# A change to a kernel

A Trainium2 kernel in raw Bass. Each change is traced through the code before it is run; then its result is given, and at the end why.

## The inputs

From the reference program:

~~~python
D_MODEL = 1024
BATCH = 1
SEQ = 256
DEPTH = 1
A_HEADS = 8
A_HEAD_DIM = 64
A_WIDTH = A_HEADS * A_HEAD_DIM
IDX_HEADS = 4
IDX_DIM = 64
TOPK_MAX = 256
B_HEADS = 8
B_NOPE_DIM = 64
B_ROPE_DIM = 32
B_QK_DIM = B_NOPE_DIM + B_ROPE_DIM
B_V_DIM = 64
B_WIDTH = B_HEADS * B_V_DIM
Q_LORA = 256
KV_LORA = 128
ROPE_THETA = 10000.0
REL_BUCKETS = 32
REL_MAX_DIST = 128
N_BRANCHES = 2
D_FF = 4 * D_MODEL
Q_BLOCK = 128
EPS = 1e-6
NEG_INF = -1e30
IN_SIZES = (A_WIDTH, A_HEAD_DIM, A_HEAD_DIM, IDX_HEADS * IDX_DIM, IDX_DIM, IDX_HEADS,
            Q_LORA, KV_LORA, B_ROPE_DIM, N_BRANCHES * D_MODEL)
D_IN = sum(IN_SIZES)
DEPTH_2 = 2
N_MIXERS = 2
N_HEADS = 16
HEAD_DIM = 64
ATTN_WIDTH = N_HEADS * HEAD_DIM
A_KV_HEADS = 2
A_WINDOW = 128
B_KV_HEADS = 2
CMP_BLOCK = 32
CMP_STRIDE = 16
CMP_HIDDEN = 256
SEL_BLOCK = 64
SEL_TOPK = 16
SEL_LOCAL = 2
B_WINDOW = 512
REL_MAX_DIST_2 = 1024
D_FF_2 = -(-(8 * D_MODEL) // (3 * 256)) * 256
BLOCK_Q = 128
SEL_QCHUNK = 64
RMS_EPS = 1e-6
def setup_inputs(seed=0):
    out = dict(first_inputs(seed))
    for name, value in second_inputs(seed + 1).items():
        if name != "x":
            out[name + "_2"] = value
    return out
def setup_inputs(seed=0):
    import zlib
    import numpy as np
    out = dict(_drawn_inputs(seed))
    spreads = {}
    factors = {'b_gate': 8.0,
     'q_latent_norm_g': 8.0,
     'kv_latent_norm_g': 8.0,
     'mlp_norm_g': 3.018,
     'attn_norm_2': 3.616,
     'a_b_qkv_2': 4.778,
     'a_sinks_2': 4.181,
     'b_cmp_pos_2': 4.162}
    for name, (base, spread) in spreads.items():
        noise = np.random.default_rng([zlib.crc32(name.encode()), seed]).standard_normal(out[name].shape)
        drawn = base * np.exp(spread * noise) if base else spread * noise
        out[name] = jnp.asarray(drawn.astype(out[name].dtype))
    for name, factor in factors.items():
        out[name] = (out[name] * factor).astype(out[name].dtype)
    return out
~~~

## The kernel

This version passes the check below. Parts that the changes do not touch are left out, as marked.

~~~python
import math
from contextlib import ExitStack
import numpy as np
import concourse.bass as bass
from concourse import mybir
from concourse.alu_op_type import AluOpType as ALU
F32 = mybir.dt.float32
F32R = mybir.dt.float32r
BF16 = mybir.dt.bfloat16
I32 = mybir.dt.int32
ACT = mybir.ActivationFunctionType
AX = mybir.AxisListType
# ... lines 13 to 25 left out
NC = (T - 32) // 16 + 1
# ... lines 27 to 80 left out
def weight_slots():
# ... lines 82 to 130 left out
    for layer in range(2):
        if layer == 1:
# ... lines 133 to 135 left out
            begin("cmp")
# ... lines 137 to 161 left out
def build_program(nc, A, out):
    ctx = ExitStack()
    with ctx:
# ... lines 165 to 198 left out
        biasC = sb("biasC", [P, NT, NC, 16])
# ... lines 200 to 210 left out
        ckh = sb("ckh", [P, 2, NC], F32R)
        ckl = sb("ckl", [P, 2, NC], F32R)
# ... lines 213 to 246 left out
        xch = sb("xch", [P, 2, 16 * 2 * NC], F32R, where=s4)
        xcl = sb("xcl", [P, 2, 16 * 2 * NC], F32R, where=s4)
# ... lines 249 to 291 left out
        c_hid = area(work, 13184, 2, 2, 2 * NC)
        c_v = area(work, 13334, 2, HD)
        gate48 = area(work, 13462, NT, 48)
        c_tmp = area(work, 21888, 3, 4 * 2 * NC)
        y_out = area(work, 0, NT, D)
        xc_raw = area(work, 18304, 2, 16 * 2 * NC)
        rope_tmp = area(work, 16768, 4, MH * MR // 2)
        psum = [ctx.enter_context(nc.psum_tensor(f"bank{i}", [P, 512], F32)) for i in range(8)]
# ... lines 300 to 365 left out
        v_free = sem("ffn_pair_done")
        sq_step = sem("relu_times_root")
        glu_seq = sem("glu_order")
        cx_hi = sem("compressor_in_hi")
        cx_done = sem("compressor_in_done")
        cg = sem("gelu_steps")
        x_pos = sem("compressor_positions_added")
        g48_e = sem("branch_gates_exp_done")
        cg_in = sem("gelu_argument_ready")
        cg_e = sem("gelu_exp_done")
        tab_in = sem("shifted_table_loaded")
        thr_in = sem("thresholds_loaded")
        norm_done_c = sem("latents_normalised")
        stored = sem("out_stored")
        ST = {k: v[1] for k, v in STAGE.items()}
        SL = {k: v[0] for k, v in STAGE.items()}
        N_VEC, N_CONST, N_LATE = 12, 9, 7
        block = ctx.enter_context(nc.Block())
        def tile_view(ring, n):
            _, kc, _, _, width = TILES[n]
            return ring[n % HL][:, 0:kc * width].rearrange("p (k n) -> p k n", k=kc)
        def raw_view(n):
            s, kc, pitch, c0, width = TILES[n]
            return raw[s % RAW][:, 0:kc * pitch].rearrange("p (k n) -> p k n", k=kc)[:, :, c0:c0 + width]
        last_tile = {}
        for n, t in enumerate(TILES):
            last_tile[t[0]] = n
        def head(buf, h):
            return buf[HD * (h % 2):HD * (h % 2) + HD, h // 2, :]
        UNITS = []
        for t in range(NT):
            UNITS.append(dict(name="mla", t=t, nk=P * (t + 1), scale=MQ ** -0.5, y=4,
                              q=lambda h, t=t: mq[0:MQ, h, P * t:P * t + P],
                              k=lambda h, t=t: mk[0:MQ, h, 0:P * (t + 1)],
                              v=lambda h, c: mv[:, c, h, :],
                              bias=lambda h, t=t: causal[t][:, :]))
        for t in range(NT):
            UNITS.append(dict(name="dsa", t=t, nk=P * (t + 1), scale=HD ** -0.5, y=0,
                              q=lambda h, t=t: head(aq, h)[:, P * t:P * t + P],
                              k=lambda h, t=t: ak[HD * (h % 2):HD * (h % 2) + HD, 0:P * (t + 1)],
                              v=lambda h, c: av[:, c, :],
                              bias=lambda h, t=t: bias1[t][:, h, :]))
        for g in range(2):
            for t in range(NT):
                UNITS.append(dict(name="swa", t=t, nk=P * (t + 1), scale=HD ** -0.5, y=4 * g, sink=g,
                                  q=lambda h, t=t, g=g: qs[:, 8 * g + h, P * t:P * t + P],
                                  k=lambda h, t=t, g=g: (kh[:, 0, g, 0:P * (t + 1)], kl[:, 0, g, 0:P * (t + 1)]),
                                  v=lambda h, c, g=g: v2[:, 0, c, HD * g:HD * g + HD],
                                  bias=lambda h, t=t, g=g: bias2[:, 8 * g + h, P * (1 - t):T]))
        for g in range(2):
            for w in range(2):
                for t in range(NT):
                    u = dict(name=("slc", "win")[w], t=t, nk=P * (t + 1), scale=HD ** -0.5, branch=1 + w, g=g,
                             q=lambda h, t=t, g=g: qs[:, 8 * g + h, P * t:P * t + P],
                             k=lambda h, t=t, g=g, w=w: (kh[:, w, g, 0:P * (t + 1)], kl[:, w, g, 0:P * (t + 1)]),
                             v=lambda h, c, g=g, w=w: v2[:, w, c, HD * g:HD * g + HD],
                             bias=lambda h, t=t, g=g: bias2[:, 8 * g + h, P * (1 - t):T])
                    u["first"] = w == 0
                    UNITS.append(u)
        for g in range(2):
# ... lines 426 to 432 stand in the diff
        FIRST_UNIT = {"one": 0, "swa": 4, "nsa": 8}
# ... lines 434 to 441 stand in the diff
                return s_full(u, k)[:, :, NC * UNITS[u]["g"]:NC * UNITS[u]["g"] + NC]
            return s_full(u, k)
        def t_out(u, k):
            C, rows = (UNITS[u]["nk"] + P - 1) // P, min(P, UNITS[u]["nk"])
            return psum[T_BANK + k % 2][0:rows, 0:2 * C * P].rearrange("p (j c q) -> p j c q", j=2, c=C)
        EVA = (["ak", "iq0", "tables0", "tables1", "biasC", "iq1", "ik", "cq0", "cq1", "ckv", "krT", "aq0", "aq1", "aq2", "aq3",
                "uq00", "uq01", "uq10", "uq11", "qT0", "qT1", "qT2", "qT3"]
               + ["svT", "vslcT", "g48T", "vwinT", "kcmp", "vcmp", "craw0", "craw1", "chid", "xo0", "xo2"])
        EVD = ["cols", "oh_up", "av", "iw", "kr", "ukv00", "ukv01", "ukv10", "ukv11", "kT0", "kT1", "kT2", "kT3",
               "sq0", "sq1", "sq2", "sq3", "sk", "sq4", "sv", "sq5", "sq6", "sq7",
               "nq0", "nq1", "nq2", "nq3", "kslc", "kwin", "vslc", "nq4", "vwin", "g48", "nq5", "nq6", "nq7",
               "ck", "cv", "xo1", "xo3"]
        ev = {n: (ev_act, i + 1) for i, n in enumerate(EVA)} | {n: (ev_dve, i + 1) for i, n in enumerate(EVD)}
        NORM = {}
        for i, n in enumerate(["attn", "mlp", "mid", "attn2_0", "ffn2_0", "attn2_1", "ffn2_1", "final"]):
            NORM[n] = i
        PAIR = {n: i for i, n in enumerate(n for n in NORM if n != "mid")}
        SUM_OF = {"mlp": "out", "mid": "ff2", "ffn2_0": "wo0", "attn2_1": "down0", "ffn2_1": "wo1", "final": "down1"}
        SUMMED = list(SUM_OF)
        SQ_AT, _n = {}, 0
        BY_POOL = {name: 4 if name in ("ffn2_0", "ffn2_1") else 7 for name in SUMMED}
        for name in NORM:
            SQ_AT[name] = _n
            _n += KC - BY_POOL[name] if name in SUMMED else 4
        SUM_AT, _n = {}, 0
        for name in SUMMED:
            SUM_AT[name] = _n
            _n += BY_POOL[name] + 1
        VARW = [(n, {"cq": 256, "ckv": 128}.get(n, D)) for n in
                ["attn", "cq", "ckv", "mlp", "mid", "attn2_0", "ffn2_0", "attn2_1", "ffn2_1", "final"]]
        LATE = {"mlp": "out", "ffn2_0": "wo0", "ffn2_1": "wo1"}
        LATE_OF = {v: k for k, v in LATE.items()}
        H_AT, ND_AT, _n, _m = {}, {}, 0, 0
        for name in PAIR:
            H_AT[name], ND_AT[name] = _n, _m
            _n += 8 if name in LATE else 4
            _m += 0 if name in LATE else 4
        FF_NORM = {"ff1": "mlp", "gu0": "ffn2_0", "gu1": "ffn2_1"}
        NORM_G = {"attn": COL["attn_norm_g"], "mlp": COL["mlp_norm_g"], "attn2_0": COL["attn_norm_2"],
                  "ffn2_0": COL["ffn_norm_2"], "attn2_1": COL["attn_norm_2"] + 8, "ffn2_1": COL["ffn_norm_2"] + 8}
        LAST_HALF = {"out": 0, "wo0": KC, "wo1": KC}
        RES = {"out": 1, "ff2": 2, "mid": 3, "wo0": 4, "down0": 5, "wo1": 6, "down1": 7}
        CHUNK0 = {"ff1": 0, "gu0": FF1 // P, "gu1": FF1 // P + FF2 // P}
        GLU0 = {"gu0": 3, "gu1": 3 + 3 * (FF2 // P)}
        LOOP = {"ff1": (8, 3, 1, 1024), "ff2": (8, 3, 1, 256), "gu0": (8, 5, 0, 512), "gu1": (8, 5, 0, 512),
                "down0": (4, 3, 1, 256), "down1": (4, 3, 1, 256)}
        def norm_var_bank(i):
            return 2 + i % 2
        def x_ready(pe_or, name, fc):
            pe_or.wait_ge(x_done, 8 * RES[name] + fc + 1)
        fills = [0] * 8
        filled = {}
        @block.tensor
        def _(pe):
            released = {}
            def open_bank(b, reader):
                if b in released:
                    pe.wait_ge(*released[b])
                released[b] = reader
            def close_bank(mm, name, b):
# ... lines 502 to 589 left out
            for j in range(2):
# ... lines 591 to 593 left out
                if j == 0:
# ... lines 595 to 604 left out
                    for t in range(NT):
                        for c in range(NC):
                            at = P * t - 16 * c + 225
                            for i in range(3):
                                mm = pe.matmul(psum[4][:, 16 * (NC * t + c):16 * (NC * t + c) + 16],
# ... lines 610 to 619 left out
            for t in range(NT):
                nk = P * (t + 1)
                for e in range(2):
                    b = 4 + 2 * t + e
                    open_bank(b, (relu_idx, 2 * t + e + 1))
                    for j in range(2):
                        mm = pe.matmul(psum[b][:, nk * j:nk * j + nk], iq[64 * e:64 * e + 64, j, P * t:P * t + P],
                                       ik[64 * e:64 * e + 64, 0:nk], start=True, stop=True)
# ... lines 628 to 695 left out
            def scores(u):
                U = UNITS[u]
                for k in range(4):
                    open_bank(S_BANK + k, (s_seen, 4 * u + k + 1))
# ... lines 700 to 706 left out
                    close_bank(mm, f"S{u}{k}", S_BANK + k)
            def transposes(u, groups=(0, 1, 2, 3)):
                U = UNITS[u]
                rows = min(P, U["nk"])
                for k in groups:
                    pe.wait_ge(p_ready, 4 * u + k + 1)
                    open_bank(T_BANK + k % 2, (pt_ready, 4 * u + k + 1))
                    o = t_out(u, k)
                    for j in range(2):
                        for c in range(o.shape[2]):
                            h = PAIRS[k] + 2 * j
                            mm = pe.transpose(o[:, j, c, :], s_buf[u % 2][:, h, rows * c:rows * c + rows], ident[:, :])
                    close_bank(mm, f"T{u}{k}", T_BANK + k % 2)
            def values(u):
                U = UNITS[u]
                rows, C = min(P, U["nk"]), (U["nk"] + P - 1) // P
# ... lines 723 to 731 left out
            def rows_to_columns(u):
                i = Y_UNITS.index(u)
                if "branch" in UNITS[u]:
# ... lines 735 to 737 left out
                src = y_acc[UNITS[u]["g"]][UNITS[u]["t"]] if "branch" in UNITS[u] else y_tok
# ... lines 739 to 832 left out
            for layer in range(2):
# ... lines 834 to 885 left out
                else:
# ... lines 887 to 913 left out
                    def compressor(i):
                        kv, j = i // 4, i % 4
                        m = ST["cmp"] + i
# ... lines 917 to 920 left out
                        wh, wl = tile_view(w_hi, m), tile_view(w_lo, m)
                        for k in range(4):
                            jp = 4 * j + k
                            at = slice(2 * NC * jp, 2 * NC * (jp + 1))
                            mm = mm3(half(0)[0:2 * NC, :], xch[:, kv, at], xcl[:, kv, at],
                                     wh[:, k, :], wl[:, k, :], jp == 0, jp == 15)
                        mm.then_inc(tiles_done, 1)
                    transposes(10, (0, 1))
                    pe.wait_ge(*ev["nq7"])
                    scores(12)
                    transposes(10, (2, 3))
                    pe.wait_ge(*ev["vwin"])
                    values(10)
                    projected(14, 0, "vcmp")
                    transposes(11, (0, 1))
                    scores(13)
                    transposes(11, (2, 3))
                    values(11)
                    for i in range(3):
                        compressor(i)
                    transposes(12, (0, 1))
                    compressor(3)
                    transposes(12, (2, 3))
                    scores(14)
                    values(12)
                    compressor(4)
                    transposes(13, (0, 1))
                    compressor(5)
                    transposes(13, (2, 3))
                    scores(15)
                    values(13)
                    compressor(6)
                    compressor(7)
                    transposes(14, (0, 1))
                    pe.wait_ge(*ev["craw1"])
                    open_bank(0, ev["chid"])
                    for kv in range(2):
                        for f in range(2):
                            at = 2 * NC * (2 * kv + f)
                            mm = pe.transpose(psum[0][:, at:at + 2 * NC], craw[0:2 * NC, kv, P * f:P * f + P],
                                              ident[0:2 * NC, 0:2 * NC])
                    close_bank(mm, "chid", 0)
                    transposes(14, (2, 3))
                    values(14)
                    transposes(15, (0, 1))
                    pe.wait_ge(cg, 1)
                    pe.wait_ge(late_in, 16 * N_LATE)
                    open_bank(0, ev["ck"])
                    for f in range(2):
                        mm = pe.matmul(half(0)[0:HD, 0:2 * NC], cw2[:, 0, f, :], c_hid[:, 0, f, :], start=(f == 0), stop=(f == 1))
                    close_bank(mm, "ck", 0)
                    open_bank(2, ev["cv"])
                    for g in range(2):
                        for f in range(2):
                            mm = pe.matmul(half(2)[0:NC, HD * g:HD * g + HD], c_hid[:, 1, f, NC * g:NC * g + NC],
                                           cw2[:, 1, f, :], start=(f == 0), stop=(f == 1))
                    close_bank(mm, "cv", 2)
                    transposes(15, (2, 3))
                    values(15)
# ... lines 980 to 991 stand in the diff
                    rows_to_columns(17)
                    transposes(18, (2, 3))
                    values(18)
                    first_half(0, 2)
                    transposes(19, (0, 1))
                    first_half(1, 3)
                    rows_to_columns(18)
                    transposes(19, (2, 3))
                    first_half(2, 4)
                    values(19)
                    for fc in range(3, 7):
                        first_half(fc, 2 + fc % 3)
                    rows_to_columns(19)
                    first_half(7, 3)
                square_projection(f"wo{layer}", yh, yl, lambda k: (y_done, 8 + 4 * layer))
                main_variance(f"ffn2_{layer}")
                for b in range(2):
                    pe.wait_ge(*released[b])
                name = f"gu{layer}"
                stage_loop(name, lambda i, n0, more: up_tiles(i, n0, more, name))
                up_tiles(5, ST[name] + 40, 0, name, 4)
                name = f"down{layer}"
                stage_loop(name, lambda i, n0, more: down_tiles(i, n0, more, name))
                for b in range(2):
                    released[b] = (x_done, 8 * RES[name] + 7 + b)
            main_variance("final")
            for b in (0, 2, 1, 3):
                pe.wait_ge(norm_done, ND_AT["final"] + 2 + 2 * (b % 2))
                open_bank(4 + b, ev[f"xo{b}"])
                for k in range(4):
                    mm = pe.transpose(psum[4 + b][:, P * k:P * k + P],
                                      bigc[:, 4 * (b % 2) + k, P * (b // 2):P * (b // 2) + P], ident[:, :])
                close_bank(mm, f"xo{b}", 4 + b)
        @block.scalar
        def _(act):
            ordered = [0]
            next_hi = [0]
            def step(ins):
                ordered[0] += 1
                ins.then_inc(act_seq, 1)
            def settled():
                act.wait_ge(act_seq, ordered[0])
            def split_high(n, turn=0, more=0):
                slot = TILES[n][0]
                act.wait_ge(raw_full[slot % RAW], 32 * (slot // RAW + 1) + turn)
                if n >= HL:
                    act.wait_ge(tiles_done, n - HL + 1 + more)
                act.activation(tile_view(w_hi, n), raw_view(n), ACT.Copy).then_inc(hi_done, 1)
            def prefetch(n):
                while next_hi[0] <= min(n, len(TILES) - 1):
                    split_high(next_hi[0])
                    next_hi[0] += 1
            def tile(n):
                prefetch(n + 3)
                act.wait_ge(tiles_done, n + 1)
            def half(b, j=0):
                return psum[b][:, T * j:T * j + T]
            act.dma_start(ident[:, :], A["c_ident"]).then_inc(ident_in, 16)
            loads = [(rows_b[:, :], A["b_cmp_pos_2"][0].rearrange("v (j a) d -> (v j) (a d)", a=2))]
# ... lines 1051 to 1105 left out
            for j in range(2):
                tile(n + 1 + j)
                act.activation(iq[:, j, :], half(5 + j), ACT.Copy).then_inc(ev_act, 1)
                if j == 0:
# ... lines 1110 to 1113 left out
                    act.activation(biasC[:, :, :, :], psum[4][:, 0:NT * NC * 16].rearrange("p (t c h) -> p t c h", t=NT, c=NC),
# ... lines 1115 to 1121 left out
            for t in range(NT):
                nk = P * (t + 1)
                for e in range(2):
                    act.wait_ge(*filled[f"dots{t}{e}"])
                    act.activation(relu_d[t][:, e:e + 3:2, :],
                                   psum[4 + 2 * t + e][:, 0:2 * nk].rearrange("p (j s) -> p j s", j=2),
# ... lines 1128 to 1184 left out
            def exps(u, k):
                U = UNITS[u]
                act.wait_ge(s_seen, 4 * u + k + 1)
                for j in range(2):
                    h = PAIRS[k] + 2 * j
                    s = s_buf[u % 2][:, h, 0:U["nk"]]
# ... lines 1191 to 1196 left out
            def take_transposed(u, k):
                if k == 0 and u:
                    act.wait_ge(*filled[f"V{u - 1}"])
                act.wait_ge(*filled[f"T{u}{k}"])
                o = t_out(u, k)
                h = PAIRS[k]
                act.activation(PT[0:o.shape[0], h:h + 3:2, 0:o.shape[2], :], o, ACT.Copy).then_inc(pt_ready, 1)
# ... lines 1204 to 1221 left out
            def take_columns(u):
                U = UNITS[u]
# ... lines 1224 to 1247 left out
            def up_tiles(i, n0, turn, more, name, count=8):
                for j in range(count):
# ... lines 1250 to 1266 left out
                    act.activation(hidh[:, bass.ds(local, 1), :], v_buf[:, (j if name == "ff1" else j // 2) % 2, :].unsqueeze(1),
# ... lines 1268 to 1292 left out
            for layer in range(2):
# ... lines 1294 to 1362 left out
                else:
                    for j in range(4):
                        query_high(n + j, j, j % 2)
                    def keys_high(m, w, b):
                        tile(m)
                        for g in range(2):
                            both_halves(lambda o: kh[o, w, g, :], psum[b][HD * g:HD * g + HD, 0:T]).then_inc(q_hi, 1)
                    def compressor_rows(m, kv):
                        tile(m)
                        for g in range(2):
                            for a in range(2):
                                src = psum[0][HD * g:HD * g + HD, a:a + 1]
                                src = bass.AP(tensor=src.tensor, offset=src.offset, ap=[src.ap[0], [2, 16], [16, NC]])
                                dst = xc_raw[HD * a:HD * a + HD, kv, :].rearrange("p (j g c) -> p j g c", j=16, g=2)
                                ins = act.activation(dst[:, :, g, :], src, ACT.Copy)
                        ins.then_inc(ev_act, 1)
                    def compressor_high(kv):
                        act.wait_ge(x_pos, kv + 1)
                        act.activation(xch[:, kv, :], xc_raw[:, kv, :], ACT.Copy).then_inc(cx_hi, 1)
                    def compressed_rows(kv):
                        act.wait_ge(tiles_done, ST["cmp"] + 4 * kv + 4)
                        act.activation(craw[0:2 * NC, kv, :], half(0)[0:2 * NC, :], ACT.Copy).then_inc(ev_act, 1)
                    def exps_behind(u, *groups):
                        for k in groups:
                            exps(u, k)
                    keys_high(n + 4, 0, 6)
                    tile(n + 5)
                    act.activation(vT[:, 0, :], psum[7][:, 0:T], ACT.Copy).then_inc(ev_act, 1)
                    tile(n + 6)
                    act.activation(vT[0:48, 2, :], psum[0][0:48, 0:T], ACT.Copy).then_inc(ev_act, 1)
                    keys_high(n + 7, 1, 1)
                    tile(n + 8)
                    act.activation(vT[:, 1, :], psum[0][:, 0:T], ACT.Copy).then_inc(ev_act, 1)
                    exps_behind(8, 0, 1)
                    query_high(n + 9, 4, 0)
                    exps_behind(8, 2, 3)
                    act.wait_ge(*filled["g48"])
                    act.activation(gate48[:, :, :], psum[1][:, 0:96].rearrange("p (t n) -> p t n", t=NT), ACT.Exp,
                                   scale=-1.0).then_inc(g48_e, 1)
                    take_transposed(8, 0)
                    take_transposed(8, 1)
                    exps_behind(9, 0)
                    query_high(n + 10, 5, 0)
                    take_transposed(8, 2)
                    take_transposed(8, 3)
                    exps_behind(9, 1, 2)
                    query_high(n + 11, 6, 0)
                    exps_behind(9, 3)
                    take_transposed(9, 0)
                    take_transposed(9, 1)
                    exps_behind(10, 0)
                    query_high(n + 12, 7, 0)
                    take_transposed(9, 2)
                    take_transposed(9, 3)
                    exps_behind(10, 1, 2, 3)
                    compressor_rows(n + 13, 0)
                    take_transposed(10, 0)
                    take_transposed(10, 1)
                    exps_behind(11, 0)
                    take_transposed(10, 2)
                    take_transposed(10, 3)
                    exps_behind(11, 1)
# ... lines 1425 to 1433 stand in the diff
                    exps_behind(12, 1, 2)
                    compressor_high(1)
                    exps_behind(12, 3)
                    prefetch(n + 20)
                    take_transposed(12, 0)
                    take_transposed(12, 1)
                    prefetch(n + 21)
                    exps_behind(13, 0)
                    take_transposed(12, 2)
                    take_transposed(12, 3)
                    compressed_rows(0)
                    prefetch(n + 22)
                    exps_behind(13, 1, 2, 3)
                    prefetch(n + 23)
                    take_transposed(13, 0)
                    take_transposed(13, 1)
                    exps_behind(14, 0)
                    take_transposed(13, 2)
                    take_transposed(13, 3)
                    exps_behind(14, 1, 2, 3)
                    prefetch(n + 24)
                    compressed_rows(1)
                    take_transposed(14, 0)
                    take_transposed(14, 1)
                    act.wait_ge(*filled["chid"])
                    act.activation(c_hid[:, :, :, :], psum[0][:, 0:8 * NC].rearrange("p (v f c) -> p v f c", v=2, f=2),
                                   ACT.Copy).then_inc(ev_act, 1)
                    exps_behind(15, 0)
                    take_transposed(14, 2)
                    take_transposed(14, 3)
# ... lines 1464 to 1470 stand in the diff
                    for i in range(2):
                        ins = act.activation(ckh[HD * i:HD * i + HD, :, :], half(0)[0:HD, 0:2 * NC].rearrange("p (g c) -> p g c", g=2),
                                             ACT.Copy)
                    ins.then_inc(q_hi, 1)
# ... lines 1475 to 1487 stand in the diff
                    take_columns(17)
                    take_transposed(18, 2)
                    take_transposed(18, 3)
                    exps_behind(19, 1, 2, 3)
                    prefetch(ST["wo1"] + 4)
                    take_transposed(19, 0)
                    take_transposed(19, 1)
                    prefetch(ST["wo1"] + 5)
                    take_columns(18)
                    take_transposed(19, 2)
                    take_transposed(19, 3)
                    prefetch(ST["wo1"] + 10)
                    take_columns(19)
                prefetch(ST[f"wo{layer}"] + LAST_HALF[f"wo{layer}"] + 3)
                late_norm(f"ffn2_{layer}")
                name = f"gu{layer}"
                act.preload_act_table_set("sigmoid_and_others")
                stage_loop(name, lambda i, n0, turn, more: up_tiles(i, n0, turn, more, name))
                up_tiles(5, ST[name] + 40, 0, 0, name, 4)
                stage_loop(f"down{layer}", only_splits(4))
            norm("final", 8 * RES["down1"])
            for b in (0, 2):
                act.wait_ge(*filled[f"xo{b}"])
                act.activation(y_out[:, b // 2, 0:512], psum[4 + b][:, :], ACT.Copy).then_inc(ev_act, 1)
        @block.vector
        def _(dve):
            ordered = [0]
            next_lo = [0]
            def step(ins):
                ordered[0] += 1
                ins.then_inc(dve_seq, 1)
            def settled():
                dve.wait_ge(dve_seq, ordered[0])
            def split_low(n, more=0):
                dve.wait_ge(hi_done, n + 1 + more)
                dve.tensor_tensor(tile_view(w_lo, n), raw_view(n), tile_view(w_hi, n).bitcast(F32), ALU.subtract)\
                   .then_inc(lo_done, 1)
            def prefetch(n):
                while next_lo[0] <= min(n, len(TILES) - 1):
                    split_low(next_lo[0])
                    next_lo[0] += 1
            def tile(n):
                prefetch(n + 3)
                dve.wait_ge(tiles_done, n + 1)
            def half(b, j=0):
                return psum[b][:, T * j:T * j + T]
            def small(ap, shape):
                return ap.broadcast_to(shape)
            dve.memset(rtmp[:, 0:1], 0.0).then_inc(v_done, 2)
            dve.memset(rtmp[:, 1:2], 0.0).then_inc(glu_seq, 3)
            dve.memset(t33[NB:NB + 1, :], NEG).then_inc(neg_row, 1)
            for b in range(4):
                dve.wait_ge(*filled[f"xT{b}"])
                dve.tensor_copy(x[:, 2 * b:2 * b + 2, :], psum[4 + b][:, :].rearrange("p (k t) -> p k t", k=2)).then_inc(x_done, 2)
            dve.wait_ge(*filled["cols"])
            dve.tensor_copy(cols[:, :], psum[0][:, 0:NVEC + 32]).then_inc(ev_dve, 1)
            dve.wait_ge(*ev["cols"])
            VARN = {n: i + 1 for i, n in enumerate(["attn", "cq", "ckv", "mlp", "mid", "attn2_0", "ffn2_0", "attn2_1", "ffn2_1", "final"])}
            def root(name, width):
# ... lines 1547 to 1633 left out
            def index_score(t):
                nk = P * (t + 1)
                dve.wait_ge(relu_idx, 2 * t + 2)
                acc = causal[t][:, 0:nk]
                for h in range(4):
                    step(dve.scalar_tensor_tensor(out=score[t][:, 0:nk], in0=relu_d[t][:, h, 0:nk], scalar=iw[:, t, h:h + 1],
                                                  in1=acc, op0=ALU.mult, op1=ALU.add))
                    settled()
                    acc = score[t][:, 0:nk]
            def take_largest(t, first, last):
                nk = P * (t + 1)
                for r in range(first, last):
                    src = score[t] if r == 0 else picked[t]
                    step(dve.max(max8[:, :], src[:, 0:nk]))
                    settled()
                    step(dve.match_replace(out=picked[t][:, 0:nk], in_to_replace=max8[:, :], in_values=src[:, 0:nk],
                                           imm_value=LOW2))
                    settled()
            def mask_bias(t):
                nk = P * (t + 1)
                step(dve.tensor_tensor(picked[t][:, 0:nk], picked[t][:, 0:nk], score[t][:, 0:nk], ALU.is_equal))
                settled()
                step(dve.scalar_tensor_tensor(out=picked[t][:, 0:nk], in0=picked[t][:, 0:nk], scalar=NEG, in1=causal[t][:, 0:nk],
# ... lines 1657 to 1659 left out
                step(dve.tensor_tensor(bias1[t][:, :, :], bias1[t][:, :, :],
                                       picked[t][:, 0:nk].unsqueeze(1).broadcast_to([P, HU, nk]), ALU.add))
# ... lines 1662 to 1761 left out
            def soften(u):
                U = UNITS[u]
                nk = U["nk"]
                for k in range(4):
# ... lines 1766 to 1768 left out
                    for j in range(2):
                        h = PAIRS[k] + 2 * j
                        h8 = 8 * U["sink"] + h if "sink" in U else None
                        ins = dve.tensor_tensor_reduce(out=s_buf[u % 2][:, h, 0:nk], in0=s_out(u, k)[:, j, :], in1=U["bias"](h),
# ... lines 1773 to 1782 left out
            def finish(u):
                U = UNITS[u]
# ... lines 1785 to 1810 left out
            def y_low(u):
                U = UNITS[u]
# ... lines 1813 to 1925 left out
            def ff2_tiles(i, n0, more):
                for j in range(8):
                    split_low_ahead(n0 + j, more)
                for f in range(2):
                    dve.wait_ge(tiles_done, n0 + 7 + f + more)
                    xf = x[:, bass.ds(2 * i + f, 1), :]
                    dve.tensor_tensor(xf, half(f).unsqueeze(1), xf, ALU.add).then_inc(x_done, 1)
            def down_tiles(i, n0, more):
                for f in range(2):
# ... lines 1935 to 1937 left out
                    xf = x[:, bass.ds(2 * i + f, 1), :]
# ... lines 1939 to 1946 left out
            for layer in range(2):
# ... lines 1948 to 2018 left out
                else:
                    def compressor_positions(kv):
# ... lines 2021 to 2023 left out
                        dve.tensor_tensor(xr, xr, cols[:, c0:c0 + 16].unsqueeze(2).broadcast_to([P, 16, 2 * NC]), ALU.add)\
# ... lines 2025 to 2041 left out
                    dve.wait_ge(bias2_in, 32 * P // COPIES)
                    soften(8)
                    query_low(n + 9, 4, 0, 18 + 12)
                    values_in_rows(1, 6)
                    soften(9)
                    dve.wait_ge(g48_e, 1)
                    step(dve.tensor_scalar(gate48[:, :, :], gate48[:, :, :], 1.0, None, ALU.add))
                    settled()
                    dve.reciprocal(gate48[:, :, :], gate48[:, :, :]).then_inc(ev_dve, 1)
                    dve.wait_ge(*ev["g48"])
                    query_low(n + 10, 5, 0, 18 + 14)
                    soften(10)
                    finish(8)
                    query_low(n + 11, 6, 0, 18 + 16)
                    query_low(n + 12, 7, 0, 18 + 18)
                    soften(11)
                    finish(9)
                    prefetch(n + 16)
                    soften(12)
                    compressor_positions(0)
                    finish(10)
                    compressor_low(0)
                    prefetch(n + 17)
                    soften(13)
                    compressor_positions(1)
                    finish(11)
                    prefetch(n + 18)
                    compressor_low(1)
                    prefetch(n + 20)
                    prefetch(n + 21)
                    soften(14)
                    finish(12)
                    prefetch(n + 23)
                    soften(15)
                    finish(13)
                    prefetch(n + 24)
                    dve.wait_ge(*ev["chid"])
                    ch4 = c_hid[:, :, :, :].rearrange("p a b c -> p (a b c)")
                    ct = [c_tmp[:, i, :] for i in range(3)]
                    step(dve.tensor_tensor(ct[2], ch4, ch4, ALU.mult))
                    settled()
                    step(dve.tensor_scalar(ct[2], ct[2], 0.044715, 1.0, ALU.mult, ALU.add))
                    settled()
                    step(dve.tensor_tensor(ct[0], ct[2], ch4, ALU.mult))
                    settled()
                    dve.tensor_scalar(ct[0], ct[0], -50.0, None, ALU.max).then_inc(cg_in, 1)
                    dve.wait_ge(cg_e, 1)
                    step(dve.tensor_scalar(ct[1], ct[1], 1.0, None, ALU.add))
                    settled()
                    step(dve.reciprocal(ct[1], ct[1]))
                    settled()
                    dve.tensor_tensor(ch4, ch4, ct[1], ALU.mult).then_inc(cg, 1)
                    finish(14)
                    dve.wait_ge(q_hi, 18 + 21)
                    for i in range(2):
                        ins = dve.tensor_tensor(ckl[HD * i:HD * i + HD, :, :], half(0)[0:HD, 0:2 * NC].rearrange("p (g c) -> p g c", g=2),
                                                ckh[0:HD, :, :].bitcast(F32), ALU.subtract)
                        if i == 0:
                            step(ins)
# ... lines 2101 to 2110 stand in the diff
                    y_low(16)
                    finish(17)
                    y_low(17)
                    finish(18)
                    add_half(0, 2)
                    add_half(1, 3)
                    y_low(18)
                    add_half(2, 4)
                    finish(19)
                    for fc in range(3, 7):
                        add_half(fc, 2 + fc % 3)
                    y_low(19)
                    add_half(7, 3)
                square_projection(f"wo{layer}", COL["a_b_o_2"] if layer == 0 else None)
                root(f"ffn2_{layer}", D)
                prefetch(ST[f"gu{layer}"] + 2)
                name = f"gu{layer}"
                stage_loop(name, lambda i, n0, more: up_tiles(i, n0, more, name))
                up_tiles(5, ST[name] + 40, 0, name, 4)
                stage_loop(f"down{layer}", down_tiles)
            norm("final", COL["final_norm_2"])
            for b in (1, 3):
                dve.wait_ge(*filled[f"xo{b}"])
                dve.tensor_copy(y_out[:, b // 2, 512 * (b % 2):512 * (b % 2) + 512], psum[4 + b][:, :]).then_inc(ev_dve, 1)
        @block.gpsimd
        def _(pool):
            pool.memset(eps[:, :], EPS).then_inc(eps_in, 1)
            pool.memset(ones[:, :], 1.0).then_inc(pool_ready, 1)
            pos = A["positions"]
            pool.dma_start(pos_i[:, 0:T], pos.broadcast_to([P, T])).then_inc(pos_loaded, 16)
            for i in range(4):
                pool.dma_start(pos_i[NB * i:NB * i + NB, T:T + 64], pos[0:1, 64 * i:64 * i + 64].broadcast_to([NB, 64]))\
                    .then_inc(pos_loaded, 16)
            pool.dma_start(pos_i[:, T + 64:T + 64 + NT], pos[0, :].rearrange("(t p) -> p t", p=P),
                         allow_slow_non_contiguous=True).then_inc(pos_loaded, 16)
            pool.dma_start(inv_freq[:, :], A["c_inv_freq"].broadcast_to([P, MR // 2])).then_inc(pos_loaded, 16)
            pool.dma_start(thr[:, :], A["c_thr"]).then_inc(thr_in, 16)
            pool.wait_ge(pool_ready, 1)
            pool.memset(tab4[:, 1, :], 0.0).then_inc(pool_seq, 1)
            pool.wait_ge(pool_seq, 1)
            for i in range(4):
                pool.dma_start(tab4[NB * i + 1:NB * i + NB, 1, :], A["rel_bias"][0:NB - 1, :]).then_inc(tab_in, 16)
            loads = [(oh[0:NB + 1, 0, :], A["c_oh_window"]), (oh[0:NB + 1, 1, :], A["c_oh_full"]),
                     (oh[0:NB + 1, 2, :], A["c_oh_up"]), (t33[0:NB, :], A["rel_table_2"]), (diag4[:, :], A["c_diag4"])]
            for i in range(4):
                loads.append((tab4[NB * i:NB * i + NB, 0, :], A["rel_bias"]))
            assert len(loads) == N_CONST
            for dst, src in loads:
                pool.dma_start(dst, src).then_inc(consts, 16)
            loads = [(causal[0][:, :], A["c_causal"][0:P, 0:P]), (causal[1][:, :], A["c_causal"][P:T, :]),
                     (row_valid[:, :], A["c_row_valid"]),
                     (sinks[:, :], A["a_sinks_2"][0:1, :].broadcast_to([P, 16])),
                     (bv_row[:, :], A["a_b_qkv_2"][0:1, 1152:1280].broadcast_to([P, P])),
                     (cw2[:, 0, :, :], A["b_cmp_w2_2"][0, 0].rearrange("(f p) n -> p f n", p=P)),
                     (cw2[:, 1, :, :], A["b_cmp_w2_2"][0, 1].rearrange("(f p) n -> p f n", p=P))]
            assert len(loads) == N_LATE
            for dst, src in loads:
                pool.dma_start(dst, src).then_inc(late_in, 16)
            pool.wait_ge(tab_in, 64)
# ... lines 2170 to 2175 left out
            def load_bias(w):
                each = P // COPIES
                for b in range(each):
                    src = bass.AP(tensor=tables.tensor, offset=tables.offset + w * 16 * COPIES * SPAN + 2 * P - b,
                                  ap=[[SPAN - each, COPIES], [COPIES * SPAN, 16], [1, T]])
                    pool.dma_start(bias2[b:P:each, :, :], src).then_inc(bias2_in, 16)
            def hidden_low(i, name, count, c0=None):
                for j in range(count):
# ... lines 2184 to 2186 left out
                    pool.tensor_tensor(hidl[:, bass.ds(local, 1), :], v_buf[:, j % 2, :].unsqueeze(1),
                                       hidh[:, bass.ds(local, 1), :].bitcast(F32), ALU.subtract).then_inc(v_free, 1)
# ... lines 2189 to 2197 left out
            def sum_squares(name):
# ... lines 2199 to 2209 left out
                if stage in LOOP:
                    with pool.Fori(0, count) as i:
                        chunk(i, bass.ds(i, 1))
# ... lines 2213 to 2226 left out
        def _(sp):
# ... lines 2228 to 2234 left out
            def load_slot(s, more=0, cols_more=0, turn=0):
# ... lines 2236 to 2239 left out
                for name, layer, k0, k, c0, c, dk, dc in loads:
                    sp.dma_start(view[:, dk:dk + k, dc:dc + c], weight(name, layer)[:, k0:k0 + k, bass.ds(c0 + cols_more, c)])\
# ... lines 2242 to 2277 left out
~~~

## The check

Each version is built for the chip and then run in the instruction-level simulator with its race detector on. The run must end, and the outputs must be finite and agree with the reference within bounds. A version can fail by a data race, a semaphore race, a deadlock, NaN or inf, wrong values, a read of memory that it has not written, or a refusal by the build. The simulator fills memory that was never written with NaN and refuses most reads of bytes that still belong to an earlier tile.

## Change 1, to the kernel above

~~~diff
--- before.py
+++ after.py
@@ -426,7 +426,7 @@
             for t in range(NT):
                 UNITS.append(dict(name="cmp", t=t, nk=NC, scale=HD ** -0.5, branch=0, g=g, first=False, y=4 * g,
                                   q=lambda h, t=t, g=g: qs[:, 8 * g + h, P * t:P * t + P],
-                                  k=lambda h: (ckh[:, :, :], ckl[:, :, :]),
+                                  k=lambda h: (repeated(ckh), repeated(ckl)),
                                   v=lambda h, c, g=g: c_v[0:NC, g, :],
                                   bias=lambda h, t=t, g=g: biasC[:, t, :, 8 * g + h]))
         Y_UNITS = [n for n, u in enumerate(UNITS) if "y" in u]
@@ -434,8 +434,14 @@
         LAST_UNIT = {"one": 3, "swa": 7, "nsa": 19}
         PAIRS = [0, 1, 4, 5]
         S_BANK, T_BANK, V_BANK, Y_BANK = 2, 6, 1, 0
+        C_TIMES = 8
+        def repeated(keys):
+            a = keys[:, :, :]
+            return bass.AP(tensor=a.tensor, offset=a.offset, ap=[a.ap[0], [0, C_TIMES], [1, 2 * NC]])
         def s_full(u, k):
-            nk = 2 * NC if UNITS[u]["name"] == "cmp" else UNITS[u]["nk"]
+            if UNITS[u]["name"] == "cmp":
+                return psum[S_BANK + k][:, :].rearrange("p (j s) -> p j s", j=2)[:, :, 0:2 * NC * C_TIMES]
+            nk = UNITS[u]["nk"]
             return psum[S_BANK + k][:, 0:2 * nk].rearrange("p (j s) -> p j s", j=2)
         def s_out(u, k):
             if UNITS[u]["name"] == "cmp":
@@ -980,12 +986,14 @@
                     pe.wait_ge(*ev["ck"])
                     scores(16)
                     scores(17)
-                    transposes(16)
+                    transposes(16, (0, 1))
                     scores(18)
+                    transposes(16, (2, 3))
                     pe.wait_ge(*ev["cv"])
                     values(16)
-                    transposes(17)
+                    transposes(17, (0, 1))
                     scores(19)
+                    transposes(17, (2, 3))
                     rows_to_columns(16)
                     values(17)
                     transposes(18, (0, 1))
@@ -1425,9 +1433,9 @@
                     compressor_high(0)
                     exps_behind(11, 2, 3)
                     compressor_rows(n + 14, 1)
-                    prefetch(n + 18)
                     take_transposed(11, 0)
                     take_transposed(11, 1)
+                    prefetch(n + 18)
                     exps_behind(12, 0)
                     take_transposed(11, 2)
                     take_transposed(11, 3)
@@ -1464,7 +1472,6 @@
                     act.wait_ge(cg_in, 1)
                     act.activation(c_tmp[:, 1, :], c_tmp[:, 0, :], ACT.Exp, scale=-2.0 * math.sqrt(2.0 / math.pi)).then_inc(cg_e, 1)
                     exps_behind(15, 1, 2, 3)
-                    prefetch(n + 26)
                     take_transposed(15, 0)
                     take_transposed(15, 1)
                     act.wait_ge(*filled["ck"])
@@ -1475,13 +1482,20 @@
                     take_transposed(15, 2)
                     take_transposed(15, 3)
                     exps_behind(16, 0, 1, 2, 3)
-                    for k in range(4):
-                        take_transposed(16, k)
-                        exps_behind(17, k)
-                    for k in range(4):
-                        take_transposed(17, k)
-                        exps_behind(18, k)
+                    prefetch(n + 26)
+                    take_transposed(16, 0)
+                    take_transposed(16, 1)
+                    exps_behind(17, 0, 1)
+                    take_transposed(16, 2)
+                    take_transposed(16, 3)
+                    exps_behind(17, 2, 3)
+                    take_transposed(17, 0)
+                    take_transposed(17, 1)
+                    exps_behind(18, 0, 1)
+                    take_transposed(17, 2)
+                    take_transposed(17, 3)
                     take_columns(16)
+                    exps_behind(18, 2, 3)
                     take_transposed(18, 0)
                     take_transposed(18, 1)
                     exps_behind(19, 0)
@@ -2101,10 +2115,10 @@
                     ins.then_inc(ev_dve, 1)
                     dve.wait_ge(*filled["cv"])
                     dve.tensor_copy(c_v[0:NC, :, :], half(2)[0:NC, 0:2 * HD].rearrange("p (g d) -> p g d", g=2)).then_inc(ev_dve, 1)
-                    prefetch(n + 26)
                     finish(15)
                     soften(16)
                     soften(17)
+                    prefetch(n + 26)
                     soften(18)
                     finish(16)
                     soften(19)
~~~

### Trace

1. Hunks in order.
   (a) The `cmp` key operand becomes `(repeated(ckh), repeated(ckl))`.
   (b) `C_TIMES = 8` and `repeated` are added. `s_full` for `cmp` now covers 240 columns in each 256-column half of banks 2 to 5.
   (c) PE: `transposes(16)` and `transposes(17)` are each split around `scores(18)` and `scores(19)`.
   (d) ACT: `prefetch(n + 18)` moves behind `take_transposed(11, 0/1)`.
   (e) ACT: `prefetch(n + 26)` is removed from its place behind `exps_behind(15, 1, 2, 3)`.
   (f) ACT: it returns after the exps of 16, and the order of takes, exps and `take_columns(16)` for 16 to 18 changes.
   (g) DVE: `prefetch(n + 26)` moves from before `finish(15)` to after `soften(17)`.

2. Sizes. `NC = (T - 32) // 16 + 1` with T=256 gives 15, so `2 * NC` is 30 and 8 repeats make 240. A bank is 512 fp32, viewed as j=2 by s=256. The halves occupy columns 0..239 and 256..495. Each matmul output is 240 columns inside one bank, under the 512 limit.

3. Is the repeated operand right? `ckh` is `[P, 2, NC]`, so its row is 30 contiguous elements. The pattern `[a.ap[0], [0, 8], [1, 30]]` keeps dim 0 as the partition step and reads elements 0..29 eight times. It never leaves the row, which matters because the Trainium skill (SBUF) says later dims run along the partition without wrapping. Repeat r puts key s at output column 30r+s. `s_out` slices `NC * g : NC * g + NC`, which is 0..14 for g=0 and 15..29 for g=1. Both lie in repeat 0, the same keys as before. Moving and output counts are both 240. The old pair was already `[2, 15]` against a flat 30, so differing dim splits are accepted. A repeated read writes nothing twice.

4. Does the operand keep its dtype and its written bytes? `ckh` and `ckl` are declared `F32R` through `sb`, and the AP is built on their tensor, so the dtype should follow. The body of `sb` is left out. The ACT copies write `ckh` on both partition halves, all 30 columns. The DVE subtracts write `ckl` the same way, ending in `ev["ck"]`. PE has `pe.wait_ge(*ev["ck"])` before `scores(16)`. Nothing unwritten is read.

5. Accumulation flags. The Trainium skill (PSUM) says a first matmul clears written-bits over the whole 2 KiB bank. Two groups, j=0 and j=1, share a bank now as they did at columns 0..29 and 30..59. The wide units with nk=256 use this same 256-column layout. The matmul loop is left out, but the printed change alters only widths. No new overlap between the groups arises: 239 is below 256.

6. Name scope. `repeated` is defined after the lambda but before any engine block calls it, in the same function. `s_full` is called only from the blocks and helpers, so the late binding resolves.

7. Could `soften(18)` overwrite `s_buf[0]` before the late `transposes(16, (2, 3))` reads it? Both use `u % 2 == 0`. The waits in `soften` are left out. The unchanged code already has `transposes(10, (0, 1))`, `scores(12)`, `transposes(10, (2, 3))`, and the same with 11 and 13, so `scores(u)` alone did not order the reuse there. The same function body serves 18 and 19, with u-2 equal to 16 and 17. The printed lines show no branch that would treat these units differently.

8. PE, ACT and DVE run by hand from 16.
   - PE: `scores(16)` needs bank 2 released by `ev["cv"]`, given by DVE before `finish(15)`.
   - `scores(17)` needs `s_seen` 65..68 from `soften(16)`.
   - DVE goes on to `soften(17)`, giving 69..72, then prefetch.
   - ACT does exps 16, giving `p_ready` 65..68.
   - PE does T16 groups 0 and 1 into banks 6 and 7.
   - `scores(18)` needs `s_seen` 69..72, which does not depend on T16.
   - T16 groups 2 and 3 need `pt_ready` 65 and 66, from ACT's takes right after its prefetch.
   No cycle so far.

9. Continuation.
   - ACT: exps 17 groups 0, 1 need `s_seen` 69, 70, already given. Take 16 groups 2, 3 need T16 2, 3. These give `pt_ready` 67, 68.
   - PE `values(16)` follows, then T17 groups 0, 1 with `p_ready` 69, 70.
   - `scores(19)` needs `s_seen` 73..76 from `soften(18)`, whose inputs, scores 18 and T16, are already issued.
   - ACT exps 17 groups 2, 3, then take 17 groups 0, 1 after `V16`.
   - PE T17 groups 2, 3 need `pt_ready` 69, 70, just given.
   - ACT exps 18 groups 0, 1 need `soften(18)`, which waits on nothing later.
   - Take 17 groups 2, 3 need T17 2, 3. Increments of `p_ready` and `pt_ready` stay in ascending order, so the counts keep their meaning.

10. Does `take_columns(16)` before exps 18 groups 2, 3 close a loop? It needs PE `rows_to_columns(16)`, issued before `values(17)` and after T17. That needs DVE `finish(16)`, which follows `soften(18)` and needs `V16`. None of these wants exps 18 groups 2, 3. Those are first wanted by `transposes(18, (2, 3))`, later on PE. DVE's `soften(19)` wants scores 19 and T17, both earlier. `y_low(16)` comes after it. The loop does not close.

11. The moved prefetches. ACT's `tile(n + 14)` already split through n+17. Tile n+18 is first consumed by `compressor(3)`, after `transposes(12, (0, 1))`. Take 11 groups 0, 1 need `V10` and T11 0, 1, both on PE before any compressor, so the delay is safe. DVE's `split_low(n+18)` still waits `hi_done`.

12. For n+25 and n+26, ACT waits in `split_high` for `raw_full` and `tiles_done`. DVE reaches its prefetch after `soften(17)`, which needs scores 17 and T15 but no ACT work beyond exps and takes already done. DVE then waits on `hi_done`, given by ACT after exps 16, which `soften(16)` enabled. Consumers are the `first_half` calls, far later. Ring reuse is still guarded by `tiles_done` in `split_high`; the later place only helps it. No wait disappeared with the moved lines.

13. Forecast. The riskiest new access is the late T16 and T17 read of `s_buf` against `soften(18)` and `soften(19)`. The unchanged 10/12 and 11/13 orders show that `soften` must carry its own guard. The second risk is the zero-step moving operand, closed by in-row addressing and equal counts of 240. The queues show no cycle, so a pass is expected. The residue of doubt lies in the left-out `scores` and `soften` lines.

Verdict before the run: it passes the check (chance of passing: 88 in 100).

### Result

The version passed the check. It also gave the right result on a Trainium2 chip.

## Why change 1 passed

A near version deadlocked:

~~~text
DeadlockException: Deadlock detected!
simulate(): machine quiescent with 55 timeline(s) still parked — deadlock:
  core 0 I-10409: parked on SemWait { wait: SyncWait { sync_type: semaphore, id: 110, ant_name: Some("tile_hi_done"), wait_mode: sem_ge_imm, wait_value: Some(224), wait_reg: None }, receive_overhead_ns: 7 }
  core 0 I-11219: parked on SemWait { wait: SyncWait { sync_type: semaphore, id: 126, ant_name: Some("x_chunk_done"), wait_mode: sem_ge_imm, wait_value: Some(49), wait_reg: None }, receive_overhead_ns: 35 }
[cut]
~~~

From that version to this one:

~~~diff
--- before.py
+++ after.py
@@ -2116,8 +2116,8 @@
                     dve.wait_ge(*filled["cv"])
                     dve.tensor_copy(c_v[0:NC, :, :], half(2)[0:NC, 0:2 * HD].rearrange("p (g d) -> p g d", g=2)).then_inc(ev_dve, 1)
-                    prefetch(n + 26)
                     finish(15)
                     soften(16)
                     soften(17)
+                    prefetch(n + 26)
                     soften(18)
                     finish(16)
~~~

The fragile place is the pair of moved calls `prefetch(n + 26)`. On ACT it now stands behind `exps_behind(16, 0, 1, 2, 3)`, and `exps` waits `s_seen`, 65 to 68 for unit 16, which `soften(16)` raises on DVE. On DVE, `split_low` waits `hi_done`, which that ACT prefetch raises through `split_high`. DVE must therefore run `soften(16)` before its own prefetch. In this version it does: `soften(16)`, `soften(17)`, then `prefetch(n + 26)`.

The near version differs in that one DVE line, which stood before `finish(15)`. DVE then waits for a split that ACT makes after exps 16, while ACT waits for a soften that DVE has queued after its prefetch. The message shows I-10409 parked on `tile_hi_done` at 224, a `split_low` wait by its form `n + 1 + more`; the ACT end of the cycle is likely among the cut lines. The `x_chunk_done` wait for 49 equals 8*6 + 0 + 1, the first `wo1` chunk, so it is likely downstream.

In the kernel before the change, ACT's prefetch came before exps 16, so the early DVE place was safe. The rule comes from the code; the message confirms it. The chip run is reported as correct.

The trace in hindsight. Step 12 decided it: DVE waits on `hi_done`, "given by ACT after exps 16, which `soften(16)` enabled", and DVE's prefetch follows `soften(17)`. Steps 8 to 10 trace the remaining queues; their recounted values (65 to 68, 69 to 72, 73 to 76) hold.

Step 13 ranked the late `s_buf` read as riskiest, though the near version broke at the prefetch pair. Steps 5 and 7 rested on left-out `scores` and `soften` lines, and step 12 on unseen `raw_full` lines and on T15 as a need of `soften(17)`. The pass settles these doubts for the simulator, and the chip's right result agrees.

To carry over. When a prefetch that one engine splits and another finishes is moved past work on the first engine, check that the second engine issues whatever that work waits for before its own half of the prefetch.
